# A change to a kernel

A Trainium2 kernel in Tile for eight cores. Each change is traced through the code before it is run; then its result is given, and at the end why.

## The inputs

From the reference program:

~~~python
D_MODEL = 1024
BATCH = 1
SEQ = 512
DEPTH = 2
CHUNK = 64
D_FF = 2816
SSD_WIDTH = D_MODEL // 2
SSD_HEAD_DIM = 64
SSD_HEADS = SSD_WIDTH // SSD_HEAD_DIM
SSD_GROUPS = 2
SSD_STATE = 64
SSD_CONV = 4
SSD_CONV_DIM = SSD_WIDTH + 2 * SSD_GROUPS * SSD_STATE
HG_WIDTH = D_MODEL - SSD_WIDTH
HG_HEADS = 8
HG_VAL_HEAD = HG_WIDTH // HG_HEADS
HG_KEY_HEAD = 64
HG_KEY_DIM = HG_HEADS * HG_KEY_HEAD
HG_CHUNK = 16
D_MIX = SSD_WIDTH + HG_WIDTH
D_PROJ = SSD_WIDTH + SSD_CONV_DIM + SSD_HEADS + 2 * HG_KEY_DIM + 2 * HG_WIDTH
NORM_EPS = 1e-6
kernel_name = "hymba_ssd_hgrn2_macaron_trunk"
_drawn_inputs = setup_float32
def setup_float32(seed: int = 0) -> dict:
    key = jax.random.key(0)
    ks = jax.random.split(key, 24)
    f32 = jnp.float32
    def nrm(k, shape, fan_in):
        return jax.random.normal(k, shape, f32) * (fan_in ** -0.5)
    def gain(k, shape):
        return 1.0 + 0.05 * jax.random.normal(k, shape, f32)
    u = jax.random.uniform(ks[11], (DEPTH, SSD_HEADS), f32)
    dt0 = jnp.exp(u * (jnp.log(0.1) - jnp.log(0.001)) + jnp.log(0.001))
    dt_bias = dt0 + jnp.log(-jnp.expm1(-dt0))
    return {
        "x": jax.random.normal(ks[0], (BATCH, SEQ, D_MODEL), f32),
        "ffn1_norm": gain(ks[1], (DEPTH, D_MODEL)),
        "ffn1_w_gate": nrm(ks[2], (DEPTH, D_MODEL, D_FF), D_MODEL),
        "ffn1_w_up": nrm(ks[3], (DEPTH, D_MODEL, D_FF), D_MODEL),
        "ffn1_w_down": nrm(ks[4], (DEPTH, D_FF, D_MODEL), D_FF),
        "mix_norm": gain(ks[5], (DEPTH, D_MODEL)),
        "w_in": nrm(ks[6], (DEPTH, D_MODEL, D_PROJ), D_MODEL),
        "ssd_conv_w": nrm(ks[7], (DEPTH, SSD_CONV, SSD_CONV_DIM), SSD_CONV),
        "ssd_conv_b": 0.02 * jax.random.normal(ks[8], (DEPTH, SSD_CONV_DIM), f32),
        "ssd_dt_bias": dt_bias,
        "ssd_a_log": jnp.log(jax.random.uniform(ks[9], (DEPTH, SSD_HEADS), f32, 1.0, 16.0)),
        "ssd_d": gain(ks[10], (DEPTH, SSD_HEADS)),
        "ssd_norm_w": gain(ks[12], (DEPTH, SSD_WIDTH)),
        "hg_lb_logits": 0.5 * jax.random.normal(ks[13], (DEPTH, HG_KEY_DIM), f32),
        "hg_norm_w": gain(ks[14], (DEPTH, HG_VAL_HEAD)),
        "w_out": nrm(ks[15], (DEPTH, D_MIX, D_MODEL), D_MIX),
        "ffn2_norm": gain(ks[16], (DEPTH, D_MODEL)),
        "ffn2_w_gate": nrm(ks[17], (DEPTH, D_MODEL, D_FF), D_MODEL),
        "ffn2_w_up": nrm(ks[18], (DEPTH, D_MODEL, D_FF), D_MODEL),
        "ffn2_w_down": nrm(ks[19], (DEPTH, D_FF, D_MODEL), D_FF),
        "final_norm": gain(ks[20], (D_MODEL,)),
    }
def setup_float32(seed=0):
    import zlib
    import numpy as np
    out = dict(_drawn_inputs(seed))
    spreads = {}
    factors = {'ssd_conv_b': 2.851}
    for name, (base, spread) in spreads.items():
        noise = np.random.default_rng([zlib.crc32(name.encode()), seed]).standard_normal(out[name].shape)
        drawn = base * np.exp(spread * noise) if base else spread * noise
        out[name] = __import__('jax').numpy.asarray(drawn.astype(out[name].dtype))
    for name, factor in factors.items():
        out[name] = (out[name] * factor).astype(out[name].dtype)
    return out
def setup_inputs():
    return {k: jnp.asarray(v).astype(jnp.bfloat16) for k, v in setup_float32(0).items()}
~~~

## The kernel

This version passes the check below.

~~~python
import numpy as np
import ml_dtypes
import concourse.bass as bass
from concourse import mybir
BF = mybir.dt.bfloat16
F32 = mybir.dt.float32
ACTF = mybir.ActivationFunctionType
ALU = mybir.AluOpType
EPS = 1e-6
SHARD = ("core_a", "core_b", "hbm")
NH = 2
HT = 512 // NH
TS = HT // 8
NB = HT // 128
FT = [(0, 128), (128, 128), (256, 96)]
C_HALF, C_TRI, C_STR, C_NEG, C_M16, C_NORM, C_CHK, C_ROWB = (0, 128, 256, 384, 512, 640, 704, 712)
C_N = 840
R_TA, R_TB, R_LB, R_YN, R_N = 0, 8, 16, 18, 34
def input_shard_spec():
    return {
        "ffn1_w_gate": (None, None, SHARD),
        "ffn1_w_up": (None, None, SHARD),
        "ffn1_w_down": (None, SHARD, None),
        "ffn2_w_gate": (None, None, SHARD),
        "ffn2_w_up": (None, None, SHARD),
        "ffn2_w_down": (None, SHARD, None),
    }
def _consts():
    c = np.zeros((128, C_N), np.float32)
    i = np.arange(128)
    c[:, C_HALF:C_HALF + 128] = 0.5 * np.eye(128)
    c[:, C_TRI:C_TRI + 128] = i[:, None] <= i[None, :]
    c[:, C_STR:C_STR + 128] = i[:, None] > i[None, :]
    c[:, C_NEG:C_NEG + 128] = -29952.0 * (i[:, None] > i[None, :])
    c[:, C_M16:C_M16 + 128] = (i[:, None] <= i[None, :]) & (i[:, None] // 16 == i[None, :] // 16)
    c[:64, C_NORM:C_NORM + 64] = 1.0 / 64
    c[64:, C_NORM:C_NORM + 64] = 1.0 / 256
    c[:, C_CHK:C_CHK + 8] = i[:, None] // 16 == np.arange(8)[None, :]
    c[[R_TB + 3, R_TB + 7], C_ROWB + 64:C_ROWB + 128] = 1.0
    return c.astype(ml_dtypes.bfloat16)
BIAS = {"F": 0.0, "M": 150.0, "T": 400.0, "U": 400.0}
class Op:
    def __init__(self, eng, fn, reads, writes, dur, lag=130):
        keys = lambda aps: {(ap.tensor.name, q) for ap in aps for q in range(ap.start_partition() // 64, (ap.start_partition() + ap.shape[0] + 63) // 64)}
        self.eng, self.fn, self.dur, self.lag = eng, fn, dur, 200 if eng == "P" else lag
        self.reads, self.writes = keys(reads), keys(writes)
class Lazy:
    def __init__(self, eng, name):
        self._eng, self._name = eng, name
    def __getattr__(self, meth):
        real, name = getattr(self._eng, meth), self._name
        def make(*a, **k):
            aps = [x for x in list(a) + list(k.values()) if isinstance(x, bass.AP)]
            n = 1
            for d in aps[0].shape[1:]:
                n *= d
            wide = n
            for x in aps[1:]:
                if "scan" in meth:
                    wide = 2 * n
            if name == "P":
                dur = max(16, 0.51 * n) * (4 if aps[-1].dtype == F32 else 1)
            elif name == "A":
                dur = 60 + 0.85 * n
            elif name == "G":
                dur = 60 + (0.87 if meth in ("memset", "tensor_copy") else 2.2) * n
            else:
                dur = 67 + (0.52 if meth == "tensor_scalar" else 1.04) * wide
            return Op(name, lambda: real(*a, **k), aps[1:] + ([aps[0]] if meth == "copy_predicated" else []), aps[:1], dur)
        return make
def kernel(tc, ins, outs):
    nc = tc.nc
    out = outs[0]
    V, A, P, SP, G = nc.vector, nc.scalar, nc.tensor, nc.sync, nc.gpsimd
    act = A.activation
    mm = P.matmul
    pid = nc.partition_id()
    grp = pid // 4
    groups = [list(range(8))]
    with tc.sbuf_pool(name="w", bufs=1) as wp, tc.sbuf_pool(name="k", bufs=2) as kp, \
            tc.psum_pool(name="ps", bufs=1) as pp:
        cst = wp.tile([128, C_N], BF, name="cst")
        rows = wp.tile([56, 128], BF, name="rows")
        rowb = wp.tile([R_N, 128], BF, name="rowb")
        xrow = wp.tile([64, 1024], BF, name="xrow")
        scb = wp.tile([128, 3, 2], BF, name="scb")
        identt = wp.tile([128, 128], BF, name="identt")
        ones1kt = wp.tile([128, 128], BF, name="ones1kt")
        onest = wp.tile([128, 64], BF, name="onest")
        onesf = wp.tile([128, 128], F32, name="onesf")
        epsc = wp.tile([128, 1], F32, name="epsc")
        ident, ones1k = identt[:], ones1kt[:]
        A.preload_act_table_set("natural_log_exp_and_others")
        cdram = nc.inline_tensor(_consts(), name="cst_tab")
        for h in range(NH):
            SP.dma_start(out=xrow[h * TS:(h + 1) * TS, :], in_=ins["x"][0, bass.ds(pid * TS + h * HT, TS), :])
        for n, nm in enumerate(("ffn1_norm", "mix_norm", "ffn2_norm")):
            A.dma_start(out=rows[n * 16:n * 16 + 16, :], in_=ins[nm][:, :].rearrange("l (k p) -> (l k) p", p=128))
        A.dma_start(out=rows[48:56, :], in_=ins["final_norm"][:].rearrange("(k p) -> k p", p=128))
        G.memset(identt[:], 0.0)
        G.affine_select(out=identt[:], in_=identt[:], compare_op=ALU.not_equal, fill=1.0, base=0,
                        pattern=[[-1, 128]], channel_multiplier=1)
        V.memset(ones1kt[:], 1.0 / 1024)
        V.memset(epsc[:], EPS)
        V.memset(onesf[:], 1.0)
        V.memset(onest[:], 1.0)
        brow = wp.tile([1, 2, 2, 128], BF, name="brow")
        oner = wp.tile([1, HT], BF, name="oner")
        V.memset(brow[:], 0.0)
        V.memset(oner[:], 1.0)
        Wgu, Wd, Wm, Wo = {}, {}, {}, {}
        todo = []
        pace = wp.tile([1, 4], BF, name="pace")
        def load(dst, src):
            todo.append((dst, src))
        def flush(n, gate=None):
            for _ in range(min(n, len(todo))):
                dst, src = todo.pop(0)
                if gate is not None:
                    SP.dma_start(out=pace[:], in_=gate)
                SP.dma_start(out=dst, in_=src)
        def load_ffn(l, n):
            g = wp.tile([128, 8, 704], BF, name=f"wgu{l}{n}")
            d = wp.tile([128, 3, 1024], BF, name=f"wd{l}{n}")
            wg = [ins[f"ffn{n}_w_{nm}"][l].rearrange("(k p) f -> p k f", p=128) for nm in ("gate", "up")]
            for j in range(2):
                for k in range(0, 8, 4):
                    load(g[:, k:k + 4, j * 352:j * 352 + 352], wg[j][:, k:k + 4, :])
            wd = ins[f"ffn{n}_w_down"]
            for k in range(2):
                load(d[:, k, :], wd[l, k * 128:k * 128 + 128, :])
            load(d[0:96, 2, :], wd[l, 256:352, :])
            Wgu[l, n], Wd[l, n] = g, d
        def load_mix(l):
            m = wp.tile([128, 8, 513], BF, name=f"wm{l}")
            w = ins["w_in"][l].rearrange("(k p) f -> p k f", p=128)
            cols = [(0, grp * 64 + 1024), (64, pid * 64 + 512), (128, grp * 64 + 1152), (192, pid * 64),
                    (256, pid * 64 + 2312), (320, pid * 64 + 1800), (384, pid * 64 + 2824), (448, pid * 64 + 1288)]
            for dst, src in cols:
                load(m[:, :, dst:dst + 64], w[:, :, bass.ds(src, 64)])
            load(m[:, :, 512:513], w[:, :, bass.ds(pid + 1280, 1)])
            Wm[l] = m
        def load_out(l):
            o = wp.tile([128, 8, 1024], BF, name=f"wo{l}", tag="wo")
            wo = ins["w_out"]
            for i, p0 in enumerate((64, 0)):
                w = wo[l, i * 512:i * 512 + 512, :].rearrange("(c p) n -> p c n", p=64)
                for c in range(0, 8, 4):
                    load(o[p0:p0 + 64, c:c + 4, :], w[:, c:c + 4, :])
            Wo[l] = o
        load_ffn(0, 1)
        flush(4)
        SP.dma_start(out=cst[:], in_=cdram[:, :])
        SP.dma_start(out=rowb[:], in_=cdram[0:R_N, C_ROWB:C_ROWB + 128])
        cw, cb = ins["ssd_conv_w"], ins["ssd_conv_b"]
        cwr = lambda s: cw[:, :, s].rearrange("l k c -> (l k) c")
        sB, sX, sC = bass.ds(grp * 64 + 512, 64), bass.ds(pid * 64, 64), bass.ds(grp * 64 + 640, 64)
        SP.dma_start(out=rowb[R_TA:R_TA + 8, 0:64], in_=cwr(sB))
        SP.dma_start(out=rowb[R_TA:R_TA + 8, 64:128], in_=cwr(sX))
        SP.dma_start(out=rowb[R_TB:R_TB + 8, 0:64], in_=cwr(sC))
        SP.dma_start(out=rowb[R_LB:R_LB + 2, 64:128], in_=ins["hg_lb_logits"][:, bass.ds(pid * 64, 64)])
        SP.dma_start(out=rowb[R_YN:R_YN + 16, 64:128], in_=ins["ssd_norm_w"][:, :].rearrange("l (c p) -> (l c) p", p=64))
        for l in range(2):
            SP.dma_start(out=rowb[R_YN + 8 * l:R_YN + 8 * l + 8, 0:64], in_=ins["hg_norm_w"][l:l + 1, :].to_broadcast([8, 64]))
        SP.dma_start(out=brow[0:1, :, 0, 0:64], in_=cb[:, sB].unsqueeze(0))
        SP.dma_start(out=brow[0:1, :, 0, 64:128], in_=cb[:, sX].unsqueeze(0))
        SP.dma_start(out=brow[0:1, :, 1, 0:64], in_=cb[:, sC].unsqueeze(0))
        for n, nm in enumerate(("ssd_a_log", "ssd_dt_bias", "ssd_d")):
            for l in range(2):
                SP.dma_start(out=scb[:, n, l:l + 1], in_=ins[nm][l:l + 1, bass.ds(pid, 1)].to_broadcast([128, 1]))
        load_mix(0)
        load_out(0)
        load_ffn(0, 2)
        load_ffn(1, 1)
        load_mix(1)
        half = cst[:, C_HALF:C_HALF + 128]
        tri = cst[:, C_TRI:C_TRI + 128]
        strict = cst[:, C_STR:C_STR + 128]
        negm = cst[:, C_NEG:C_NEG + 128]
        m16 = cst[:, C_M16:C_M16 + 128].bitcast(mybir.dt.uint16)
        chk = cst[:, C_CHK:C_CHK + 8]
        PB = {"F": 2, "M": 2, "B": 1}
        def psA(name, dt=F32, tag="M"):
            return pp.tile([128, 2, 256], dt, name=name, tag=tag, bufs=PB[tag])
        def psS(shape, name, dt=F32):
            return pp.tile(shape, dt, name=name, tag="S", bufs=2)
        def psR(shape, name, dt=F32):
            return pp.tile(shape, dt, name=name, tag="R", bufs=1)
        hrecv = [wp.tile([128, 8, 8, TS], BF, name=f"hrecv{h}") for h in range(NH)]
        precv = [wp.tile([128, 8, 8, TS], BF, name=f"precv{h}") for h in range(NH)]
        yrecv = [wp.tile([128, 8, TS], BF, name=f"yrecv{h}") for h in range(NH)]
        frecv = [wp.tile([128, 8, 256], BF, name=f"frecv{h}") for h in range(NH)]
        xT = [wp.tile([128, 8, TS], F32, name=f"xT{h}") for h in range(NH)]
        raw = [wp.tile([128, 2, 3 + 512], BF, name=f"raw{l}") for l in range(2)]
        SM = [wp.tile([128, NB, 128], BF, name=f"sm{i}") for i in range(NH)]
        for t in raw:
            G.memset(t[:, :, 0:3], 0.0)
        for t in SM:
            G.memset(t[:], 0.0)
        import contextlib
        stk = contextlib.ExitStack()
        stk.enter_context(tc.manual_schedule())
        shared = [t[:] for t in hrecv + precv + yrecv + frecv]
        with tc.collective(replica_groups=groups, shared_outs=shared, sems=2 + 4 * 3 * NH) as cc:
            nsem = [0]
            def exch_now(dst, src, **kw):
                s = cc.sems[nsem[0]]
                nsem[0] += 1
                inc = cc.remote_dma_broadcast_einops(dst, src, remote_sem=s, **kw)
                cc.wait_inc(s, inc, acquire=[dst])
            xps = psA("xps", BF)
            xp = xps[:].rearrange("p a b -> p (a b)").rearrange("p (k t) -> p k t", k=8)
            for k in range(8):
                P.transpose(xp[:, k, :], xrow[:, k * 128:(k + 1) * 128], ident[0:64, 0:64])
            for h in range(NH):
                V.tensor_copy(xT[h][:], xp[:, :, h * TS:(h + 1) * TS])
            tabp = psS([128, 56], "tabp", BF)
            tab = wp.tile([128, 56], F32, name="tab")
            P.transpose(tabp[:], rows[:], ident[0:56, 0:56])
            V.tensor_copy(tab[:], tabp[:])
            V, A, P, G = (Lazy(e, n) for e, n in ((nc.vector, "V"), (nc.scalar, "A"), (nc.tensor, "P"), (nc.gpsimd, "G")))
            act, mm = A.activation, P.matmul
            def exch(dst, src, **kw):
                return Op("G", lambda: exch_now(dst, src, **kw), [src], [dst], 100, 1300 if "rearrange" in kw and dst.shape[1] * dst.shape[2] <= 256 else 3400)
            def run(gen):
                for op in gen:
                    op.fn()
            def rsqrt_ms(dst, src, n0, n1):
                yield act(dst, src, ACTF.Ln, bias=epsc[n0:n1, 0:1])
                yield act(dst, dst, ACTF.Exp, scale=-0.5)
            def norm(h, widx, last=False):
                sq = kp.tile([128, 8, TS], BF, name="sq")
                yield act(sq[:], xT[h][:], ACTF.Square)
                xw = kp.tile([128, 8, TS], F32, name="xw")
                yield G.tensor_tensor(xw[:], xT[h][:], tab[:, widx * 8:widx * 8 + 8].unsqueeze(2).to_broadcast([128, 8, TS]), ALU.mult)
                st = psR([128, TS], "st")
                for k in range(8):
                    yield mm(st[:], lhsT=ones1k, rhs=sq[:, k, :], start=(k == 0), stop=(k == 7))
                rs = kp.tile([128, TS], F32, name="rs")
                yield from rsqrt_ms(rs[:], st[:], 0, 128)
                hs = kp.tile([128, 8, TS], BF, name="hs")
                yield V.tensor_tensor(hs[:], xw[:], rs[:].unsqueeze(1).to_broadcast([128, 8, TS]), ALU.mult)
                if not last:
                    yield exch(hrecv[h][:], hs[:], repeat="R p k t -> S p R k t")
                    return
                fo = kp.tile([128, 256], BF, name="fo")
                fp = psR([128, 1, 256], "fp", BF)
                for q in range(4):
                    for j in range(2):
                        yield P.transpose(fp[32 * q:32 * q + 32, 0, j * 128:j * 128 + 128], hs[:, 2 * q + j, :], ident,
                                    tile_position=(0, 32 * q))
                yield V.tensor_copy(fo[:], fp[:, 0, :])
                yield exch(frecv[h][:], fo[:], repeat="R p f -> S p R f")
                for q in range(4):
                    SP.dma_start(out=out[0, h * HT:(h + 1) * HT, q * 256:q * 256 + 256].rearrange("(r p) f -> p r f", p=TS),
                                 in_=frecv[h][32 * q:32 * q + 32])
            run(norm(0, 0))
            flush(3)
            run(norm(1, 0))
            flush(2)
            tb = wp.tile([128, R_N], F32, name="tb")
            diag = wp.tile([128, 2, 2, 4, 128], BF, name="diag")
            scf = wp.tile([128, 3, 2], F32, name="scf")
            acol = wp.tile([128, 2], F32, name="acol")
            diagD = wp.tile([128, 2, 64], BF, name="diagD")
            lbw = wp.tile([128, 8], F32, name="lbw")
            w = lambda i, n=1: lbw[64:128, i:i + n]
            lbc, lnoml = w(4), w(6)
            def setup_pe():
                V, A, P = nc.vector, nc.scalar, nc.tensor
                tbp = psS([128, R_N], "tbp", BF)
                P.transpose(tbp[:], rowb[:], ident[0:R_N, 0:R_N])
                V.tensor_copy(tb[:], tbp[:])
                for l in range(2):
                    for j in range(2):
                        for k in range(4):
                            c = (R_TA, R_TB)[j] + 4 * l + k
                            V.tensor_scalar(diag[:, l, j, k, :], ident, tb[:, c:c + 1], None, ALU.mult)
            def setup_act():
                V, act = nc.vector, nc.scalar.activation
                V.tensor_copy(scf[:], scb[:])
                act(acol[:], scf[:, 0, :], ACTF.Exp)
                V.tensor_scalar(acol[:], acol[:], -1.0, None, ALU.mult)
                V.memset(diagD[:], 0.0)
                for l in range(2):
                    V.tensor_scalar(diagD[64:128, l, :], ident[64:128, 64:128], scf[64:128, 2, l:l + 1], None, ALU.mult)
                L0, L1 = tb[64:128, R_LB:R_LB + 1], tb[64:128, R_LB + 1:R_LB + 2]
                V.tensor_tensor(w(0), L0, L1, ALU.max)
                V.tensor_tensor(w(1), L0, w(0), ALU.subtract)
                V.tensor_tensor(w(2), L1, w(0), ALU.subtract)
                act(w(1, 2), w(1, 2), ACTF.Exp)
                V.tensor_tensor(w(3), w(1), w(2), ALU.add)
                V.reciprocal(w(3), w(3))
                V.tensor_tensor(w(4), w(2), w(3), ALU.mult)
                V.tensor_tensor(w(5), w(1), w(3), ALU.mult)
                act(w(6), w(5), ACTF.Ln)
            def ffn(l, n, h, tag):
                g, d = Wgu[l, n], Wd[l, n]
                hr = hrecv[h]
                a = kp.tile([128, 3, HT], BF, name=f"a{h}", bufs=1)
                npace = 2 if (l, n, h) == (0, 1, 0) else 1
                def glu(fi, ps):
                    M = FT[fi][1]
                    e = kp.tile([128, HT], F32, name=f"e{h}")
                    yield act(e[0:M], ps[0:M, 0, :], ACTF.Exp, scale=-1.0)
                    up = kp.tile([128, HT], BF, name=f"up{h}")
                    yield act(up[0:M], ps[0:M, 1, :], ACTF.Copy)
                    gs = kp.tile([128, HT], F32, name=f"gs{h}")
                    yield V.tensor_scalar(e[0:M], e[0:M], 1e18, None, ALU.min)
                    yield V.tensor_tensor(gs[0:M], up[0:M], ps[0:M, 0, :], ALU.mult)
                    yield act(e[0:M], e[0:M], ACTF.Ln, bias=1.0)
                    yield act(e[0:M], e[0:M], ACTF.Exp, scale=-1.0)
                    yield V.tensor_tensor(a[0:M, fi, :], gs[0:M], e[0:M], ALU.mult)
                    flush(npace, a[0:1, fi, 0:4])
                prev = None
                for fi, (f0, M) in enumerate(FT):
                    ps = psA("gu", tag=tag)
                    for j in range(2):
                        for k in range(8):
                            yield mm(ps[0:M, j, :], lhsT=g[:, k, j * 352 + f0:j * 352 + f0 + M], rhs=hr[:, :, k, :],
                               start=(k == 0), stop=(k == 7))
                        if j == 0 and fi > 0:
                            yield from glu(fi - 1, prev)
                        if j == 1 and fi == 2:
                            yield from glu(fi, ps)
                    prev = ps
                snd = kp.tile([128, 8, 8, TS], BF, name=f"snd{h}", bufs=1)
                dn = {}
                def down(q, fis):
                    if q not in dn:
                        dn[q] = psA("dn", tag=tag)
                    for j in range(2):
                        dc = 2 * q + j
                        for fi in fis:
                            M = FT[fi][1]
                            yield mm(dn[q][:, j, :], lhsT=d[0:M, fi, dc * 128:dc * 128 + 128], rhs=a[0:M, fi, :],
                               start=(fi == 0 and j == 0), stop=(fi == 2 and j == 1))
                def evac(q):
                    for j in range(2):
                        dst = snd[:, :, 2 * q + j, :]
                        src = dn[q][:, j, :].rearrange("p (s t) -> p s t", s=8)
                        if j == 0:
                            yield V.tensor_copy(dst, src)
                        else:
                            yield act(dst, src, ACTF.Copy)
                    flush(npace, snd[0:1, 0, 2 * q + 1, 0:4])
                yield from down(0, (0, 1))
                yield from down(1, (0, 1))
                yield from down(0, (2,))
                yield from evac(0)
                yield from down(1, (2,))
                yield from evac(1)
                yield from down(2, (0, 1, 2))
                yield from evac(2)
                yield from down(3, (0, 1, 2))
                yield from evac(3)
                yield exch(precv[h][:], snd[:], rearrange="R p S k t -> S p R k t")
            def ffn_tail(h, widx, last=False):
                ps = psR([128, 8, TS], "red")
                for r in range(8):
                    yield mm(ps[:], lhsT=half, rhs=precv[h][:, r, :, :], start=(r == 0), stop=(r == 7))
                yield V.tensor_tensor(xT[h][:], xT[h][:], ps[:], ALU.add)
                yield from norm(h, widx, last)
            SS32 = [wp.tile([64, 64], F32, name=f"ss32_{l}") for l in range(2)]
            HS32 = [wp.tile([128, 64], F32, name=f"hs32_{l}") for l in range(2)]
            def mix(l, h):
                m, hr = Wm[l], hrecv[h]
                W = lambda nm, dt=F32, fr=HT: kp.tile([128, fr], dt, name=nm, bufs=1)
                if (l, h) == (0, 0):
                    setup_act()
                def proj(ps, j, c0):
                    for k in range(8):
                        yield mm(ps[:, j, :], lhsT=m[:, k, c0 + j * 128:c0 + j * 128 + 128], rhs=hr[:, :, k, :],
                           start=(k == 0), stop=(k == 7))
                psb = psA("pb", tag="B")
                eb = kp.tile([128, 2, HT], F32, name="eb", bufs=1)
                ef, egq = eb[64:128, 0, :], eb[:, 1, :]
                f = psb[64:128, 0, :]
                KV = W("KV", BF)
                yield from proj(psb, 0, 256)
                yield act(ef, f, ACTF.Exp, scale=-1.0)
                yield V.tensor_scalar(ef, ef, 1e18, None, ALU.min)
                yield from proj(psb, 1, 256)
                l1T = W("l1T"); l1 = l1T[64:128]
                yield act(l1, ef, ACTF.Ln, bias=1.0)
                if l == 1:
                    l2T = W("l2T"); l2 = l2T[64:128]
                    yield act(l2, ef, ACTF.Ln, bias=1.0, scale=lbc)
                yield act(egq, psb[:, 1, :], ACTF.Exp, scale=-1.0)
                tT = W("tT"); t = tT[64:128]
                yield V.tensor_tensor(t, l1, f, ALU.add)
                psa = psA("pa")
                rw = raw[l]
                r0 = 3 + HT * h
                yield from proj(psa, 0, 0)
                yield V.tensor_scalar(egq, egq, 1e18, None, ALU.min)
                yield act(KV[0:64, :], psb[0:64, 0, :], ACTF.Copy)
                BT = W("BT"); B = BT[64:128]
                for b in range(NB):
                    s_ = slice(b * 128, b * 128 + 128)
                    if l == 0:
                        yield V.tensor_tensor_scan(B[:, s_], onesf[64:128, :], l1[:, s_], 0.0, ALU.mult, ALU.subtract)
                    else:
                        yield V.tensor_tensor_scan(B[:, s_], l2[:, s_], l1[:, s_], 0.0, ALU.add, ALU.subtract)
                yield act(egq, egq, ACTF.Ln, bias=1.0)
                yield act(rw[:, 0, r0:r0 + HT], psa[:, 0, :], ACTF.Copy)
                yield from proj(psa, 1, 0)
                yield act(rw[:, 1, r0:r0 + HT], psa[:, 1, :], ACTF.Copy)
                yield act(egq, egq, ACTF.Exp, scale=-1.0)
                Bc = B.rearrange("p (c i) -> p c i", i=16)
                B4 = B.rearrange("p (b c i) -> p b c i", c=8, i=16)
                bmT = W("bmT"); bm = bmT[64:128]
                yield V.tensor_tensor(bm.rearrange("p (c i) -> p c i", i=16), Bc,
                                Bc[:, :, 7:8].to_broadcast([64, HT // 16, 16]), ALU.subtract)
                RT = kp.tile([128, NB, 8], F32, name="RT"); R = RT[64:128]
                yield V.tensor_tensor(R[:, :, 0:7], B4[:, :, 1:8, 7], B4[:, :, 0:7, 7], ALU.subtract)
                yield V.tensor_tensor(R[:, :, 7], B4[:, :, 7, 15], B4[:, :, 7, 7], ALU.subtract)
                yield V.tensor_tensor(t, t, bm, ALU.add)
                psr = psS([1, HT], "psr")
                for k in range(8):
                    yield mm(psr[:], lhsT=m[:, k, 512:513], rhs=hr[:, :, k, :], start=(k == 0), stop=(k == 7))
                dtr = kp.tile([1, HT], F32, name="dtr", bufs=1)
                keT = W("keT", BF); ke = keT[64:128]
                yield act(ke, t, ACTF.Exp, scale=-1.0, **({"bias": lnoml} if l == 1 else {}))
                yield act(R, R, ACTF.Exp)
                yield act(dtr[:], psr[:], ACTF.Copy)
                yield V.tensor_tensor(KV[64:128, :].rearrange("p (c i) -> p c i", i=16),
                                ke.rearrange("p (c i) -> p c i", i=16),
                                R.rearrange("p b c -> p (b c)").unsqueeze(2).to_broadcast([64, HT // 16, 16]), ALU.mult)
                RR = kp.tile([128, NB, 64, 8], F32, name="RR", bufs=1)
                yield G.tensor_copy(RR[64:128], R.unsqueeze(2).to_broadcast([64, NB, 64, 8]))
                yield G.memset(RR[64:128, :, :, 0:1], 0.0)
                psc = psA("pc")
                for j in range(2):
                    yield mm(psc[:, j, :], lhsT=brow[0:1, l, j, :], rhs=oner[:], start=True, stop=False)
                    for k in range(4):
                        yield mm(psc[:, j, :], lhsT=diag[:, l, j, k, :], rhs=rw[:, j, r0 - 3 + k:r0 - 3 + k + HT],
                           start=False, stop=(k == 3))
                ec = kp.tile([128, 2, HT], F32, name="ec", bufs=1)
                e1T = W("e1T"); e1 = e1T[64:128]
                yield act(e1, bm, ACTF.Exp)
                yield act(ec[:], psc[:], ACTF.Exp, scale=-1.0)
                sgq = W("sgq", BF)
                yield V.tensor_tensor(sgq[:], egq, psb[:, 1, :], ALU.mult)
                q = sgq[64:128]
                qeT = W("qeT", BF); qe = qeT[64:128]
                yield V.tensor_tensor(qe, e1, q, ALU.mult)
                psd = psS([128, NB], "psd")
                for b in range(NB):
                    yield mm(psd[:, b:b + 1], lhsT=dtr[0:1, b * 128:b * 128 + 128], rhs=onesf[0:1, 0:1], start=True, stop=True)
                dts = kp.tile([128, 8, NB], F32, name="dts")
                D = lambda i: dts[:, i, :]
                yield V.tensor_scalar(D(0), psd[:], scf[:, 1, l:l + 1], None, ALU.add)
                tpk = psS([128, NB, 128], "tpk", BF)
                for b in range(NB):
                    yield P.transpose(tpk[:, b, :], KV[:, b * 128:b * 128 + 128], ident)
                vk = kp.tile([128, NB, 128], BF, name="vk", bufs=1)
                yield act(vk[:], tpk[:], ACTF.Copy)
                yield V.scalar_tensor_tensor(D(1), D(0), -1.0, D(0), ALU.mult, ALU.min)
                yield act(D(2), D(1), ACTF.Exp)
                yield act(D(2), D(2), ACTF.Ln, bias=1.0)
                yield V.tensor_scalar(ec[:], ec[:], 1e18, None, ALU.min)
                Ve = kp.tile([128, NB, 64, 8], BF, name="Ve", bufs=1)
                for b in range(NB):
                    yield (V if b == 0 else G).tensor_tensor(Ve[:, b], vk[:, b, 0:64].unsqueeze(2).to_broadcast([128, 64, 8]),
                                                       chk.unsqueeze(1).to_broadcast([128, 64, 8]), ALU.mult)
                yield act(ec[:], ec[:], ACTF.Ln, bias=1.0)
                scp = psS([128, NB, 128], "scp")
                for b in range(NB):
                    s_ = slice(b * 128, b * 128 + 128)
                    yield mm(scp[:, b, :], lhsT=ke[:, s_], rhs=qe[:, s_], start=True, stop=True)
                sm = SM[h]
                yield V.copy_predicated(sm[:], m16.unsqueeze(1).to_broadcast([128, NB, 128]), scp[:])
                yield V.scalar_tensor_tensor(D(3), D(0), 0.0, D(2), ALU.max, ALU.add)
                yield V.tensor_scalar(D(4), D(3), acol[:, l:l + 1], None, ALU.mult)
                hib = kp.tile([128, NB], BF, name="hib")
                yield V.tensor_copy(hib[:], D(4))
                yield V.tensor_tensor(D(5), D(4), hib[:], ALU.subtract)
                yield act(ec[:], ec[:], ACTF.Exp, scale=-1.0)
                U = [psA("U0", tag="B"), psA("U1")]
                U = [u[:].rearrange("p a b -> p (a b)") for u in U]
                ST = kp.tile([128, NB, 64, 8], BF, name="ST", bufs=1)
                def scan(b):
                    yield mm(U[b][64:128, :], lhsT=vk[:, b, 64:128], rhs=Ve[:, b], start=True, stop=True)
                    yield V.tensor_tensor_scan(ST[64:128, b].rearrange("p v c -> p (v c)"), RR[64:128, b].rearrange("p v c -> p (v c)"),
                                         U[b][64:128, :], 0.0, ALU.mult, ALU.add)
                yield from scan(0)
                Tt = kp.tile([128, 2, NB, 128], BF, name="Tt", bufs=1)
                for b in range(NB):
                    yield act(Tt[:, 0, b, :], tri, ACTF.Copy, scale=D(4)[:, b:b + 1])
                    yield act(Tt[:, 1, b, :], tri, ACTF.Copy, scale=D(5)[:, b:b + 1])
                sab = kp.tile([128, 2, HT], BF, name="sab")
                yield V.tensor_tensor(sab[:], ec[:], psc[:], ALU.mult)
                eBT = W("eBT"); eB = eBT[64:128]
                yield act(eB, B, ACTF.Exp)
                sd = psA("sd")
                T2 = lambda i: Tt[:, i].rearrange("p b t -> p (b t)")
                yield mm(sd[:, 0, :], lhsT=strict, rhs=T2(0), start=True, stop=False)
                yield mm(sd[:, 0, :], lhsT=strict, rhs=T2(1), start=False, stop=False)
                yield mm(sd[:, 0, :], lhsT=ident, rhs=negm.unsqueeze(1).to_broadcast([128, NB, 128]), start=False, stop=True)
                yield mm(sd[0:64, 1, :], lhsT=onest[:], rhs=T2(0), start=True, stop=False)
                yield mm(sd[0:64, 1, :], lhsT=onest[:], rhs=T2(1), start=False, stop=True)
                Lm = kp.tile([128, NB, 128], F32, name="Lm", bufs=1)
                yield act(Lm[:].rearrange("p b t -> p (b t)"), sd[:, 0, :], ACTF.Exp)
                Ea = kp.tile([64, NB, 128], F32, name="Ea", bufs=1)
                yield act(Ea[:].rearrange("p b t -> p (b t)"), sd[0:64, 1, :], ACTF.Exp)
                qBT = W("qBT", BF); qB = qBT[64:128]
                yield G.tensor_tensor(qB, eB, q, ALU.mult)
                yield from scan(1)
                cbp = psS([128, NB, 128], "cbp")
                for b in range(NB):
                    s_ = slice(b * 128, b * 128 + 128)
                    yield mm(cbp[:, b, :], lhsT=sab[0:64, 0, s_], rhs=sab[0:64, 1, s_], start=True, stop=True)
                Gm = kp.tile([128, NB, 128], BF, name="Gm", bufs=1)
                yield V.tensor_tensor(Gm[:], Lm[:], cbp[:], ALU.mult)
                tps = psS([128, NB, 128], "tps", BF)
                for b in range(NB):
                    yield P.transpose(tps[:, b, :], sab[:, 0, b * 128:b * 128 + 128], ident)
                Bx = kp.tile([128, NB, 128], BF, name="Bx", bufs=1)
                yield V.tensor_tensor(Bx[:, :, 0:64], tps[:, :, 0:64], Lm[:, :, 127:128].to_broadcast([128, NB, 64]), ALU.mult)
                yield V.tensor_tensor(Bx[:, :, 64:128], tps[:, :, 64:128], D(3).unsqueeze(2).to_broadcast([128, NB, 64]), ALU.mult)
                CE = kp.tile([64, NB, 128], BF, name="CE", bufs=1)
                yield G.tensor_tensor(CE[:].rearrange("p b t -> p (b t)"), Ea[:].rearrange("p b t -> p (b t)"), sab[0:64, 1, :], ALU.mult)
                O = psA("O", tag="B")[:, 0, :]
                Hn = HS32[l][64:128]
                def inner_h(b):
                    first = (h == 0 and b == 0)
                    s_ = slice(b * 128, b * 128 + 128)
                    Oh = O[0:64, s_]
                    yield mm(Oh, lhsT=vk[:, b, 0:64], rhs=sm[:, b, :], start=True, stop=False)
                    if not first:
                        yield mm(Oh, lhsT=Hb[l][64:128, :], rhs=qB[:, s_], start=False, stop=False)
                    for c in range(1, 8):
                        c_ = slice(b * 128 + c * 16, b * 128 + c * 16 + 16)
                        yield mm(O[0:64, c_], lhsT=ST[64:128, b, :, c - 1], rhs=qe[:, c_], start=False, stop=(c == 7))
                    if first:
                        yield V.tensor_copy(Hn, ST[64:128, b, :, 7])
                    else:
                        yield V.scalar_tensor_tensor(Hn, Hn, eB[:, b * 128 + 127:b * 128 + 128], ST[64:128, b, :, 7], ALU.mult, ALU.add)
                    Hb[l] = kp.tile([128, 64], BF, name="Hb")
                    yield act(Hb[l][64:128], Hn, ACTF.Copy)
                def inner_s(b, cp):
                    first = (h == 0 and b == 0)
                    s_ = slice(b * 128, b * 128 + 128)
                    Oy = O[64:128, s_]
                    yield mm(Oy, lhsT=Bx[:, b, 64:128], rhs=Gm[:, b, :], start=True, stop=False)
                    yield mm(Oy, lhsT=diagD[:, l, :], rhs=sab[:, 0, s_], start=False, stop=first)
                    if not first:
                        yield mm(Oy, lhsT=Sb[l][:], rhs=CE[:, b, :], start=False, stop=True)
                    if first:
                        yield V.tensor_copy(SS32[l][:], cp[:, b, :])
                    else:
                        yield V.scalar_tensor_tensor(SS32[l][:], SS32[l][:], Ea[:, b, 127:128], cp[:, b, :], ALU.mult, ALU.add)
                    Sb[l] = kp.tile([64, 64], BF, name="Sb")
                    yield act(Sb[l][:], SS32[l][:], ACTF.Copy)
                yield from inner_h(0)
                cp = psS([64, NB, 64], "cp")
                for b in range(NB):
                    yield mm(cp[:, b, :], lhsT=Bx[:, b, 0:64], rhs=Bx[:, b, 64:128], start=True, stop=True)
                yield from inner_s(0, cp)
                yield from inner_h(1)
                yield from inner_s(1, cp)
                osq = kp.tile([64, HT], BF, name="osq", bufs=1)
                yield act(osq[:], O[0:64, :], ACTF.Square)
                ys = kp.tile([128, HT], BF, name="ys")
                yield V.tensor_tensor(ys[64:128, :], O[64:128, :], sab[64:128, 1, :], ALU.mult)
                og = kp.tile([64, HT], F32, name="og", bufs=1)
                yield V.tensor_tensor(og[:], O[0:64, :], sgq[0:64, :], ALU.mult)
                hst = psS([64, HT], "hst")
                yield mm(hst[:], lhsT=cst[0:64, C_NORM:C_NORM + 64], rhs=osq[:], start=True, stop=True)
                hrs = kp.tile([64, HT], F32, name="hrs", bufs=1)
                yield from rsqrt_ms(hrs[:], hst[:], 0, 64)
                yield V.tensor_tensor(ys[0:64, :], og[:], hrs[:], ALU.mult)
                yield exch(yrecv[h][:], ys[:].rearrange("p (s t) -> p s t", s=8), rearrange="R p S t -> S p R t")
            Sb, Hb = {}, {}
            def mix_tail(l, h, widx):
                yr = yrecv[h]
                ysq = kp.tile([128, 8, TS], BF, name="ysq")
                yield act(ysq[64:128], yr[64:128], ACTF.Square)
                yst = psR([128, 2, TS], "yst")
                for j in range(4):
                    yield mm(yst[64:128], lhsT=cst[64:128, C_NORM:C_NORM + 64],
                       rhs=ysq[64:128].rearrange("p (g j) t -> p g j t", g=2)[:, :, j, :], start=(j == 0), stop=(j == 3))
                yw = kp.tile([128, 8, TS], BF, name="yw")
                c = R_YN + 8 * l
                yield V.tensor_tensor(yw[:], yr[:], tb[:, c:c + 8].unsqueeze(2).to_broadcast([128, 8, TS]), ALU.mult)
                yrs = kp.tile([128, 2, TS], F32, name="yrs")
                yield from rsqrt_ms(yrs[64:128], yst[64:128], 64, 128)
                for g in range(2):
                    yield V.tensor_tensor(yw[64:128, 4 * g:4 * g + 4, :], yw[64:128, 4 * g:4 * g + 4, :],
                                    yrs[64:128, g, :].unsqueeze(1).to_broadcast([64, 4, TS]), ALU.mult)
                ps = psR([128, 8, TS], "red")
                for dc in range(8):
                    for c in range(8):
                        yield mm(ps[:, dc, :], lhsT=Wo[l][:, c, dc * 128:dc * 128 + 128], rhs=yw[:, c, :], start=(c == 0), stop=(c == 7))
                yield V.tensor_tensor(xT[h][:], xT[h][:], ps[:], ALU.add)
                if l == 0 and h == NH - 1:
                    load_out(1)
                    load_ffn(1, 2)
                yield from norm(h, widx)
            def stage(h):
                for l in range(2):
                    late = h == 0 or l == 1
                    yield "F", lambda t, l=l: ffn(l, 1, h, t), ("M", "F") if h == 0 else ("F",)
                    yield "T", lambda t, l=l: ffn_tail(h, 2 + l), ("T",)
                    yield "M", lambda t, l=l: mix(l, h), ("M",)
                    yield "U", lambda t, l=l: mix_tail(l, h, 4 + l), ("T",)
                    yield "F", lambda t, l=l: ffn(l, 2, h, t), ("F", "M") if late else ("F",)
                    yield "T", lambda t, l=l: ffn_tail(h, (1 if l == 0 else 6), last=(l == 1)), ("T",)
            eng = {"P": 0.0, "V": 0.0, "A": 0.0, "G": 0.0}
            wrote, used, last = {}, {}, {}
            def start(op):
                t = eng[op.eng]
                for key in op.reads:
                    if not (op.eng == "P" and last.get(key) == "P"):
                        t = max(t, wrote.get(key, 0.0))
                for key in op.writes:
                    if not (op.eng == "P" and last.get(key) == "P"):
                        t = max(t, wrote.get(key, 0.0))
                    t = max(t, used.get(key, 0.0))
                return t
            def issue(op):
                t = start(op)
                eng[op.eng] = t + op.dur
                done = t + op.dur + op.lag
                for key in op.reads:
                    used[key] = max(used.get(key, 0.0), t + op.dur + 60)
                for key in op.writes:
                    wrote[key], last[key] = done, op.eng
                op.fn()
            stages = [stage(h) for h in range(NH)]
            cur, head, holder = [None] * NH, [None] * NH, {}
            gens, held = [None] * NH, [None] * NH
            def advance(h):
                while True:
                    if cur[h] is None:
                        cur[h] = next(stages[h], None)
                        if cur[h] is None:
                            head[h] = None
                            return
                        head[h] = "lock"
                    nm, make, tags = cur[h]
                    if head[h] == "lock":
                        free = [t for t in tags if t not in holder]
                        if not free:
                            return
                        held[h] = free[0]
                        holder[free[0]] = h
                        gens[h] = make(free[0])
                    head[h] = next(gens[h], None)
                    if head[h] is not None:
                        return
                    del holder[held[h]]
                    cur[h] = None
            begun = 0
            for h in range(NH):
                advance(h)
            while any(x is not None for x in head):
                for h in range(NH):
                    if head[h] == "lock":
                        advance(h)
                est = [(start(x) - BIAS[cur[h][0]], cur[h][0] == "F", h) for h, x in enumerate(head) if isinstance(x, Op)]
                h = min(est)[2]
                issue(head[h])
                advance(h)
                begun += 1
                if begun == 16:
                    setup_pe()
        stk.close()
~~~

## The check

Each version is built for the chip and then run in the instruction-level simulator with its race detector on. The run must end, and the outputs must be finite and agree with the reference within bounds. A version can fail by a data race, a semaphore race, a deadlock, NaN or inf, wrong values, a read of memory that it has not written, or a refusal by the build. The simulator fills memory that was never written with NaN and refuses most reads of bytes that still belong to an earlier tile. Tile gives a tile its slot at its first write; tiles of one tag take their slots in the order in which the code first writes them, while other ready work may be reordered; a deadlock over slots is found when the kernel is built. The race detector takes semaphore waits and drains, with what follows from them, as order. Queue order serves between TensorE's matmuls and transposes, except in the row-tile case below; on another engine it does not order a compute instruction's write after an earlier compute instruction's read, whatever the distance. It also counts as data races, when nothing orders them, two engines on one PSUM bank and 32-partition quadrant, reads included; two matmuls from different row tiles of one tiling mode into one bank and quadrant; and two Pool instructions in which different Q7 cores both read or both write the same 16 partitions, the cores being counted from each operand's start partition. A wait on an engine's compute instruction covers its earlier compute instructions. Most reads of SBUF or PSUM bytes last written under another tensor's name are refused, padding included.

## Change 1, to the kernel above

~~~diff
--- before.py
+++ after.py
@@ -150,7 +150,7 @@
             Wo[l] = o
         load_ffn(0, 1)
         flush(4)
-        SP.dma_start(out=cst[:], in_=cdram[:, :])
+        load(cst[:], cdram[:, :])
         SP.dma_start(out=rowb[:], in_=cdram[0:R_N, C_ROWB:C_ROWB + 128])
         cw, cb = ins["ssd_conv_w"], ins["ssd_conv_b"]
         cwr = lambda s: cw[:, :, s].rearrange("l k c -> (l k) c")
@@ -240,6 +240,9 @@
                 yield from rsqrt_ms(rs[:], st[:], 0, 128)
                 hs = kp.tile([128, 8, TS], BF, name="hs")
                 yield V.tensor_tensor(hs[:], xw[:], rs[:].unsqueeze(1).to_broadcast([128, 8, TS]), ALU.mult)
+                if widx == 0 and h == 0:
+                    flush(1, hs[0:1, 0, 0:4])
+                    flush(3)
                 if not last:
                     yield exch(hrecv[h][:], hs[:], repeat="R p k t -> S p R k t")
                     return
@@ -255,7 +258,6 @@
                     SP.dma_start(out=out[0, h * HT:(h + 1) * HT, q * 256:q * 256 + 256].rearrange("(r p) f -> p r f", p=TS),
                                  in_=frecv[h][32 * q:32 * q + 32])
             run(norm(0, 0))
-            flush(3)
             run(norm(1, 0))
             flush(2)
             tb = wp.tile([128, R_N], F32, name="tb")
~~~

### Trace

1. The diff, hunk by hunk.
- Hunk 1: the `cst` DMA from `cdram` is no longer issued on SP at once; `load(cst[:], cdram[:, :])` appends it to `todo`. Touched: `cst` [128, 840] BF and the order of `todo`.
- Hunk 2: in `norm`, after the `hs` multiply and before the exchange, for `widx == 0 and h == 0`: `flush(1, hs[0:1, 0, 0:4])`, then `flush(3)`. Touched: `pace`, `hs`, SP's queue, four entries of `todo`.
- Hunk 3: the `flush(3)` between `run(norm(0, 0))` and `run(norm(1, 0))` goes.
No PSUM bank, pool tag or collective semaphore index is altered.

2. What does `todo` hold? `load_ffn(0, 1)` appends 2 x 2 gate/up pieces and 3 down pieces, 7 in all. `flush(4)` issues the four gate/up pieces. `todo` is then wd k=0, wd k=1, wd rows 256:352. The new `load` makes `cst` fourth. `load_mix(0)` follows with 8 + 1 = 9 entries, `load_out(0)` with 4, `load_ffn(0, 2)` and `load_ffn(1, 1)` with 7 each, `load_mix(1)` with 9. The first four entries are exactly three wd pieces and `cst`.

3. Which entries do the new flushes take? `flush(1, gate)` pops wd k=0, after one `pace` DMA. `flush(3)` pops wd k=1, the 96-row wd piece and `cst`. The retained `flush(2)` then pops the first two `load_mix(0)` entries, as in the old order: 3 + 2 weights before, 1 + 2 + `cst` + 2 now. Does a later paced flush come up one short, leaving a weight read before its load? No: `todo` after `flush(2)` is identical to before, 7 entries of mix 0 first.

4. Is `cst` read before it is written? Its views `half`, `tri`, `strict`, `negm`, `m16`, `chk` are taken earlier, but a view reads nothing. `norm(0, 0)` uses `ones1k`, `tab`, `epsc`, `xT`; the transposes use `identt`. `rowb` takes its own DMA from `cdram`, still direct. `setup_pe` uses `ident`, `rowb` and `tb`. The first users of `cst` are `lhsT=half` in `ffn_tail` and `chk`/`m16` in `mix`, both issued after the two `run(norm(...))` calls. The write therefore precedes every read in the code under the name `cst`, and Tile supplies the wait. Taking views ahead of the first write is also what `m[:, :, dst:dst + 64]` in `todo` does with `Wm`. Closed.

5. Is `hs` written when the gate reads it? `run` calls `op.fn()` before resuming the generator, so `yield V.tensor_tensor(hs[:], ...)` has been issued when `flush` runs. The gate is `hs[0:1, 0, 0:4]`, shape [1, 4] BF, against `pace` [1, 4] BF: same dtype, SBUF to SBUF, so no cast, which the Trainium skill reserves for GpSimd DMAs. One 8-byte transfer from SP is legal.

6. Can the condition fire again? Other calls pass `2 + l`, `4 + l`, 1 or 6, so `widx` 0 occurs only in the two initial norms; `h == 0` leaves one.

7. Does the gate close a cycle on SP? SP waits for V's `hs`, which needs `xw` (G, from `xT` and `tab`) and `rs` (A, from `st`). Those come from `xrow`, whose SP DMAs were issued first, and from `rows` on A's queue. None needs `wd`, `cst` or an exchange. The SP entries held behind the gate are needed only by later FFN and mixer work. No cycle.

8. Can `hs` or `pace` be overwritten under a DMA? The gate and the remote broadcast both read `hs`, so they do not conflict. `hs` has two slots; norm(1, 0) takes the second, and the third `hs` reuses the first with the gate as one tracked reader. The next write of `pace` is in `glu`'s flush, another SP DMA. The Trainium skill's DMA page says that one queue does not order two DMAs, so queue order cannot close it; Tile's tracked write-after-write wait on `pace` does.

9. Does moving ordinary loads ahead of `exch_now` disturb the collective? `cc.sems[nsem[0]]` is indexed only in `exch_now`, still called in the same sequence. The loads target `Wd` and `cst`, neither in `shared`. No transpose DMA is involved. Space is unchanged, with no new tile.

10. Nothing survives. The riskiest new access is the deferred write of `cst` against its first read, closed by `flush(3)` popping exactly through `cst` before `ffn_tail` issues `lhsT=half`. The gate read of `hs` is closed by `run` issuing the multiply first. The forecast is a pass with unchanged values and a different timing of the loads.

Verdict before the run: it passes the check (chance of passing: 95 in 100).

### Result

The version passed the check.

## Why change 1 passed

A near version failed with a data race:

~~~text
concourse.bass_interp.WorkerRaceCondition: Worker process crashed during simulation: 2 (exit code 1), 3 (exit code 1), 4 (exit code 1), 5 (exit code 1), 6 (exit code 1), 7 (exit code 1), 8 (exit code 1)
Worker 2 raised bass_rust.RaceCondition: Multi-core race on hrecv0_170: prior op issued by core 1, current op issued by core 0 (detected on core 1)
WRITE(hrecv0_170) without proper synchronization with prior op READ(hrecv0_170) that updates DMAHW3_88 to 64, but this WRITE only waited on DMAHW3_88 >= 48. The prior op is SDMA packets on HWDGE queue of SP (qSPDynamicHW) engines 0,1,2,3 (#23 on engine 0).
[cut]
~~~

From that version to this one:

~~~diff
--- before.py
+++ after.py
@@ -241,4 +241,7 @@
                 hs = kp.tile([128, 8, TS], BF, name="hs")
                 yield V.tensor_tensor(hs[:], xw[:], rs[:].unsqueeze(1).to_broadcast([128, 8, TS]), ALU.mult)
+                if widx == 0 and h == 0:
+                    flush(1, hs[0:1, 0, 0:4])
+                    flush(3)
                 if not last:
                     yield exch(hrecv[h][:], hs[:], repeat="R p k t -> S p R k t")
@@ -256,6 +259,4 @@
                                  in_=frecv[h][32 * q:32 * q + 32])
             run(norm(0, 0))
-            flush(1, hrecv[0][0:1, 0, 0, 0:4])
-            flush(3)
             run(norm(1, 0))
             flush(2)
~~~

The delicate place is the gate operand. `flush(1, hs[0:1, 0, 0:4])` makes SP read `hs`, a `kp` tile absent from `shared`. Its later writer is this core's own V multiply, when the third `hs` takes the first slot again, so Tile can make that write wait for the SP read.

The near version gated on `hrecv[0][0:1, 0, 0, 0:4]`, a buffer that peers overwrite in the next `norm(0, ...)`. FFN reads of `hrecv[0]` reach a peer's next write through data: `rhs=hr[:, :, k, :]` feeds `a`, then `snd`, then the `precv` exchange, and the peers' next `hs` needs that. The copy into `pace` feeds none of it.

The message shows this: core 1's SP read takes `DMAHW3_88` to 64, while core 0's write to `hrecv0_170` waited only for 48, one DMA of 16 short. The gate is that read: no other printed SP DMA reads `hrecv[0]`, and the DMA page's rule gives its four elements four engines, as in "engines 0,1,2,3".

The deciding rule, from the message, is that a remote write must be ordered after the receiver's own read. Deferring `cst` is safe because `flush(3)` issues it before `lhsT=half`.

On a chip. No chip run of this version is shown, and a pass in the simulator leaves that open.

The trace in hindsight. The forecast was right. Step 8 decided it: it names the gate as a tracked reader of the two-slot `hs`, so the third `hs` waits. Steps 2 to 4 settle the other risk, with `cst` fourth in `todo` and popped by `flush(1, ...)` plus `flush(3)`. Step 9 tests only the loads against `shared`; the trace never says that `hs` lies outside it, nor that a gate on a received buffer would race with peers, the contrast shown by the near version. The pass settles, for the simulator, the doubts of steps 7 and 8 over a cycle on SP and reuse of `hs` and `pace`.

To carry over. When a DMA is paced by a small read of some tile, check who writes that tile next: if peers do, their write must be ordered after the completion of the read; in the near version the `wd` load queued behind it on SP did not give the race detector that order. A read of a local tile is ordered by this core's own waits.
